# Transformer block: forgetting attention, gated recurrence and gated feed-forward network

A Trainium2 kernel in raw Bass, and a series of changes to it. Each change is traced through the code, then its result is given.

The kernel normalises the input, projects it, runs eight pairs of attention heads beside a gated linear recurrence, projects their joined output, adds the residual and ends with a convolved, gated feed-forward part. Each weight unit is split into a high part by ScalarE (`w_hi`) and a remainder by the Vector engine (`w_lo`) in two slots, and PE multiplies the parts into PSUM banks. The first pair is unrolled as `pair(0, False)` and the rest run as `pair(p, True)` in a loop on ScalarE, the Vector engine and PE, with the tail of one pair's attention placed inside the next pair. Pool sets up constants, stores the cumulative forget sums through `negc_d` and takes a share of the elementwise work. All order between engines comes from hand-written semaphore counts, and `Chain` orders dependent Vector instructions through `dve_chain`.

## The inputs

The reference program's inputs, by name, type and shape:

~~~text
x: float32 [1, 512, 2048]
norm_mix_pre: float32 [1, 2048]
w_in: float32 [1, 2048, 5136]
b_forget: float32 [1, 16]
conv_rnn_w: float32 [1, 4, 1024]
conv_rnn_b: float32 [1, 1024]
w_rg_a: float32 [1, 16, 64, 64]
b_rg_a: float32 [1, 1024]
w_rg_x: float32 [1, 16, 64, 64]
b_rg_x: float32 [1, 1024]
rg_lambda: float32 [1, 1024]
norm_attn_out: float32 [1, 1024]
norm_rnn_out: float32 [1, 1024]
w_out: float32 [1, 2048, 2048]
norm_mix_post: float32 [1, 2048]
norm_ffn_pre: float32 [1, 2048]
w_gate: float32 [1, 2048, 6144]
w_up: float32 [1, 2048, 6144]
conv_ffn_w: float32 [1, 3, 6144]
conv_ffn_b: float32 [1, 6144]
w_down: float32 [1, 6144, 2048]
norm_ffn_post: float32 [1, 2048]
~~~

## The kernel

This version passes the check below. Parts that the changes do not touch are left out, as marked.

~~~python
from contextlib import ExitStack
import concourse.bass as bass
from concourse import mybir
F32 = mybir.dt.float32
F32R = mybir.dt.float32r
ALU = mybir.AluOpType
ACT = mybir.ActivationFunctionType
AXX = mybir.AxisListType.X
P = 128
S = 512
D = 2048
KT = D // P
DA = 1024
NP = DA // P
HD = 64
RG_C = 8.0
FF = 3 * D
FT = FF // P
QT = S // P
UK = 8
UW = UK * P
EPS = 1e-6
SCALE = HD ** -0.5
NEG = -1e30
PER_PAIR = 10
U_MIX = 2
U_OUT = U_MIX + PER_PAIR * NP
U_FF = U_OUT + 2 * KT
U_DOWN = U_FF + 4 * FT
GROUPS = 4
PER_GROUP = FT // 2
NU = U_DOWN + GROUPS * PER_GROUP
COLS = {}
# ... lines 34 to 38 left out
    _n += _w
NPAR = _n
S_SEGS = [(3, 0, 0, 0), (2, 1, 0, 512), (0, 1, 384, 896), (1, 2, 0, 1024)]
S_COL = {q: c for q, _, _, c in S_SEGS}
T_SEGS = [(0, 0, 0, 0), (1, 1, 0, 512), (3, 1, 384, 896), (2, 2, 0, 1024)]
T_COL = {j: c for j, _, _, c in T_SEGS}
T_BANKS = [(0, 512), (512, 512), (1024, 256)]
CAUSAL = 1280
X_CHUNKS = ((0, 1), (1, 4), (4, 8), (8, 10), (10, 12), (12, 14), (14, KT))
Y_ORDER = (0, 8, 1, 2, 9, 3, 10, 4, 11, 5, 12, 6, 13, 14, 7, 15)
Y_POOL = (8, 9, 10, 11, 12, 13, 14)
Y_VECTOR = tuple(k for k in range(KT) if k not in Y_POOL)
AFTER_Y = KT + len(Y_VECTOR)
OUT_POOL = 5
LOG1P = [1.0 / n for n in (15, 13, 11, 9, 7, 5, 3)]
def word(t):
    return t.bitcast(F32)
def at_least(eng, sem, value):
    if isinstance(value, int) and value <= 0:
        return
    eng.wait_ge(sem, value)
class Chain:
    def __init__(self, eng, sem):
        self.eng, self.sem, self.base, self.n = eng, sem, 0, 0
    def __call__(self, instruction):
        self.n += 1
        instruction.then_inc(self.sem, 1)
        self.eng.wait_ge(self.sem, self.base + self.n)
    def loop(self, i, links):
        self.start, self.links = self.base + self.n, links
        self.base, self.n = self.start + i * links, 0
    def end_loop(self, rounds):
        assert self.n == self.links, self.n
        self.base, self.n = self.start + rounds * self.links, 0
def block_kernel(nc, xT, par_d, weights, gate_w, out):
    negc_d = nc.dram_tensor("negc", [2 * NP, S], F32, kind="Internal").ap()
    x1_d = nc.dram_tensor("x1_spill", [P, KT, S], F32, kind="Internal").ap()
    with ExitStack() as ctx:
        def sb_in(stack, name, shape, dt=F32):
            return stack.enter_context(nc.sbuf_tensor(name, [P, *shape], dt))
        def sb(name, shape, dt=F32):
            return sb_in(ctx, name, shape, dt)
        def sem(name):
            return ctx.enter_context(nc.semaphore(name))
# ... lines 83 to 94 left out
        banks = [ctx.enter_context(nc.psum_tensor(f"bank{i}", [P, S], F32)) for i in range(8)]
        PJ, SB, PT = banks[0:2], banks[2:5], banks[5:8]
        DOWN_BANKS = (banks[4:8], banks[0:4])
# ... lines 98 to 122 left out
        q_lo = sb_in(mix, "q_lo", [S], F32R)
        k_hi = sb_in(mix, "k_hi", [S], F32R)
        k_lo = sb_in(mix, "k_lo", [S], F32R)
        v_hi = sb_in(mix, "v_hi", [QT, P], F32R)
        v_lo = sb_in(mix, "v_lo", [QT, P], F32R)
        pt_hi = [sb_in(mix, f"pt_hi{e}", [CAUSAL], F32R) for e in range(2)]
        pt_lo = [sb_in(mix, f"pt_lo{e}", [CAUSAL], F32R) for e in range(2)]
        sm = sb_in(mix, "sm", [CAUSAL])
        negc = sb_in(mix, "negc_sb", [2, S])
        gw = sb_in(mix, "gw", [2, P])
        gw_hi = sb_in(mix, "gw_hi", [2, P], F32R)
        gw_lo = sb_in(mix, "gw_lo", [2, P], F32R)
        stats = sb_in(mix, "stats", [3, QT])
        lam4 = sb_in(mix, "lam4", [NP])
        lam8 = sb_in(mix, "lam8", [NP])
        lt = sb_in(mix, "lt", [6, NP])
        mask = sb_in(mix, "mask", [P])
        acc_b = sb_in(mix, "acc_b", [S])
        mix.close()
# ... lines 142 to 157 left out
        h_hi = (sb_in(ffn, "h_hi0", [2 * S], F32R), h_hi1)
        h_lo = (sb_in(ffn, "h_lo0", [2 * S], F32R), h_lo1)
        ffn.close()
        tail = ExitStack()
        yd_last = sb_in(tail, "yd_last", [4, S])
        sq_last = sb_in(tail, "sq_last", [4, S])
        tail.close()
        names = """par_landed hi_done split_done unit_used consts_set zeros_set
            act_hi_done act_split rnn_split sq_done sq_added sq_added_b sums_cleared sum_done std_done rms_set
            f_taken f_negabs f_exp negc_ready negc_stored negc_landed lam_negabs lam_exp lam_ready
            gw_landed gw_hi_done gw_split q_taken q_hi_done q_split k_taken k_hi_done k_split
            v_taken vt_done v_hi_done v_split x_taken xc_done xc_hi_done xc_split g_taken gel_done
            qk_done s_taken max_done exp_done probs_ready pt_done pt_hi_done pt_split pv_done ya_taken
            gates_done gates_taken gate_funcs yr_done ysq_done ynorm_ready y_scaled wo_taken o_done osq_done osum_ready
            res_landed og_scaled x1_done x1_stored x1_landed x1sq_done x1sum_ready x1sum_b_ready
            gate_taken conv_done gelu_done up_taken h_done h_hi_done h_split
            wd_taken wdsq_done wdsum_ready yd_last_done diag_done spread_done yd_scaled yd_scaled_b out_ready out_ready_b stored dve_chain""".split()
        (par_landed, hi_done, split_done, unit_used, consts_set, zeros_set,
         act_hi_done, act_split, rnn_split, sq_done, sq_added, sq_added_b, sums_cleared, sum_done, std_done, rms_set,
         f_taken, f_negabs, f_exp, negc_ready, negc_stored, negc_landed, lam_negabs, lam_exp, lam_ready,
         gw_landed, gw_hi_done, gw_split, q_taken, q_hi_done, q_split, k_taken, k_hi_done, k_split,
         v_taken, vt_done, v_hi_done, v_split, x_taken, xc_done, xc_hi_done, xc_split, g_taken, gel_done,
         qk_done, s_taken, max_done, exp_done, probs_ready, pt_done, pt_hi_done, pt_split, pv_done, ya_taken,
         gates_done, gates_taken, gate_funcs, yr_done, ysq_done, ynorm_ready, y_scaled, wo_taken, o_done, osq_done, osum_ready,
         res_landed, og_scaled, x1_done, x1_stored, x1_landed, x1sq_done, x1sum_ready, x1sum_b_ready,
         gate_taken, conv_done, gelu_done, up_taken, h_done, h_hi_done, h_split,
         wd_taken, wdsq_done, wdsum_ready, yd_last_done, diag_done, spread_done, yd_scaled, yd_scaled_b,
         out_ready, out_ready_b, stored, dve_chain) = [sem(n) for n in names]
        x_landed = [sem(f"x_landed{c}") for c in range(len(X_CHUNKS))]
        raw_landed = [sem(f"raw_landed{s}") for s in range(2)]
        def col(name, i=0):
            c = COLS[name] + i
            return par[:, c:c + 1] if isinstance(c, int) else par[:, bass.ds(c, 1)]
        def tile_of(t, i, part=slice(0, P)):
            return t[part, i] if isinstance(i, int) else t[part, bass.ds(i, 1), :].rearrange("p a s -> p (a s)")
        def two_tiles(t, ku):
            return t[:, bass.ds(ku * 2, 2), :].rearrange("p a s -> p (a s)")
        def one_col(t, i):
            return t[:, i:i + 1] if isinstance(i, int) else t[:, bass.ds(i, 1)]
        def flat(t):
            return t[:].rearrange("p a s -> p (a s)")
        def yd_tile(k):
            return yd[:, k] if k < KT - 4 else yd_last[:, k - (KT - 4)]
# ... lines 201 to 222 left out
        def _(pool):
            pool.dma_start(gw[:], gate_w[0]).then_inc(gw_landed, 16)
            pool.memset(eps[:], EPS)
            pool.memset(ones[:], 1.0).then_inc(consts_set, 1)
            pool.memset(ident[:], 0.0).then_inc(zeros_set, 1)
            pool.memset(mask[:], 0.0).then_inc(zeros_set, 1)
            pool.memset(xr[:, 0:4], 0.0).then_inc(zeros_set, 1)
            pool.memset(acc[:], 0.0).then_inc(zeros_set, 1)
            pool.memset(acc_b[:], 0.0).then_inc(zeros_set, 1)
            pool.wait_ge(zeros_set, 5)
            pool.affine_select(out=ident[:], in_=ident[:], compare_op=ALU.not_equal, fill=1.0, base=0,
                               pattern=[[-1, P]], channel_multiplier=1).then_inc(consts_set, 1)
            pool.affine_select(out=mask[:], in_=mask[:], compare_op=ALU.is_ge, fill=NEG, base=0,
                               pattern=[[-1, P]], channel_multiplier=1).then_inc(consts_set, 1)
            for i in range(KT // 2):
                pool.wait_ge(sq_done, 2 * i + 2)
                at_least(pool, sq_added, i)
                pool.tensor_tensor(acc[:], acc[:], x_sb[:, 2 * i + 1], ALU.add).then_inc(sq_added, 1)
            pool.wait_ge(sum_done, 1)
            pool.memset(acc[:], 0.0).then_inc(sums_cleared, 1)
            pool.memset(acc_b[:], 0.0).then_inc(sums_cleared, 1)
            pool.wait_ge(negc_ready, 1)
            pool.dma_start(negc_d, tt[0:2 * NP]).then_inc(negc_stored, 16)
            pool.wait_ge(negc_stored, 16)
            pool.dma_start(negc[:], negc_d[0:2].partition_broadcast(P)).then_inc(negc_landed, 16)
            with pool.Fori(1, NP) as p:
                pool.wait_ge(gw_split, p)
                pool.dma_start(gw[:], gate_w[bass.ds(p, 1)].rearrange("a p m n -> p (a m) n")).then_inc(gw_landed, 16)
                pool.wait_ge(s_taken, p * 6)
                pool.dma_start(negc[:], negc_d[bass.ds(p * 2, 2)].partition_broadcast(P)).then_inc(negc_landed, 16)
            pool.wait_ge(ysq_done, 2 * (NP - 1))
            for k in Y_POOL:
                pool.tensor_scalar(y_t[:, k], y_t[:, k], col("g_y", k), None, ALU.mult).then_inc(y_scaled, 1)
            for k in Y_POOL:
                pool.wait_ge(act_hi_done, KT + Y_ORDER.index(k) + 1)
                pool.tensor_tensor(act_lo[:, k], y_t[:, k], word(act_hi[:, k]), ALU.subtract).then_inc(rnn_split, 1)
            pool.wait_ge(ynorm_ready, 2)
            pool.wait_ge(act_split, AFTER_Y)
            for k in range(KT):
                pool.wait_ge(unit_used, U_OUT + k)
                pool.dma_start(x1[:, k], xT[:, k]).then_inc(res_landed, 16)
            pool.wait_ge(rms_set, 4)
            with pool.Fori(0, KT) as k:
                pool.tensor_tensor(tile_of(og, k), tile_of(og, k), rms[:], ALU.mult).then_inc(og_scaled, 1)
            for k in range(1, KT // 2):
                pool.wait_ge(x1sq_done, k + 1)
                at_least(pool, x1sum_ready, k - 1)
                pool.tensor_tensor(acc[:], og[:, 0] if k == 1 else acc[:], og[:, k], ALU.add).then_inc(x1sum_ready, 1)
            pool.wait_ge(x1_stored, 16 * KT)
            for k in range(KT):
                pool.wait_ge(unit_used, U_DOWN + k)
                pool.dma_start(x1_back[:, k], x1_d[:, k]).then_inc(x1_landed, 16)
            pool.wait_ge(x1_landed, 16 * KT)
            pool.wait_ge(wdsum_ready, 1)
            pool.wait_ge(rms_set, 6)
            for k in range(OUT_POOL + 1):
                if k < OUT_POOL:
                    pool.tensor_tensor(yd[:, k], yd[:, k], rms[:], ALU.mult).then_inc(yd_scaled_b, 1)
                if k:
                    pool.wait_ge(yd_scaled_b, k)
# ... lines 283 to 285 left out
        def _(act):
            def split(u, s):
                act.wait_ge(raw_landed[s], (u - s) * 8 + 16)
                at_least(act, unit_used, u - 1)
                act.activation(w_hi[:, s], raw[:, s], ACT.Copy).then_inc(hi_done, 1)
            def split_h(n, s, ku):
                if s or not isinstance(n, int) or n:
                    act.wait_ge(unit_used, n + (U_DOWN - 1))
                act.activation(h_hi[s][:], two_tiles(h_t, ku), ACT.Copy).then_inc(h_hi_done, 1)
            def root(n, bank, dst, width=D):
                act.wait_ge(sum_done, n)
                act.activation(dst, bank[:], ACT.Sqrt, scale=1.0 / width, bias=eps[:, 0:1]).then_inc(std_done, 1)
# ... lines 298 to 303 left out
            def pt_his(n, e):
                for b, (c, w) in enumerate(T_BANKS):
                    act.wait_ge(pt_done, n * 3 + (b + 1))
                    act.activation(pt_hi[e][:, c:c + w], PT[b][:, 0:w], ACT.Copy).then_inc(pt_hi_done, 1)
            def exps(n):
                for i, (qt, _, _, c) in enumerate(S_SEGS):
                    act.wait_ge(max_done, n * 4 + (i + 1))
                    seg = sm[:, c:c + P * (qt + 1)]
                    act.activation(seg, seg, ACT.Exp, bias=stats[:, 0, i:i + 1],
                                   accum_out=stats[:, 1, i:i + 1]).then_inc(exp_done, 1)
            def gates(p):
                act.wait_ge(gates_done, p)
                act.activation(rg[:], SB[1][:], ACT.Sigmoid, bias=col("b_a", p - 1)).then_inc(gates_taken, 1)
                act.activation(ig[:], SB[2][:], ACT.Sigmoid, bias=col("b_x", p - 1)).then_inc(gates_taken, 1)
            def gate_functions(p):
                act.wait_ge(gates_taken, p * 2)
                act.activation(tt[:], rg[:], ACT.Tanh, scale=one_col(lam4, p - 1)).then_inc(gate_funcs, 1)
                act.activation(ae[:], rg[:], ACT.Exp, scale=one_col(lam8, p - 1)).then_inc(gate_funcs, 1)
                act.wait_ge(gate_funcs, p * 3 - 1)
                act.activation(st[:], tt[:], ACT.Sqrt).then_inc(gate_funcs, 1)
            def v_his(p):
                act.wait_ge(vt_done, p)
                act.activation(flat(v_hi), PJ[1][:], ACT.Copy).then_inc(v_hi_done, 1)
# ... lines 327 to 331 left out
            def pair(p, prev):
                u = p * PER_PAIR + U_MIX
                split(u + 1, 1)
                if not prev:
                    x_squares(4, 10)
                if prev:
                    gates(p)
                    pt_his(p * 2 - 1, 1)
                split(u + 2, 0)
                if prev:
                    v_his(p)
                    gate_functions(p)
                else:
                    x_squares(10, KT)
                split(u + 3, 1)
                if not prev:
                    root(1, SB[2], std)
                if not prev:
                    split(u + 4, 0)
                    act.wait_ge(f_negabs, 1)
                    act.activation(w1[0:2 * NP], w1[0:2 * NP], ACT.Exp).then_inc(f_exp, 1)
                act.wait_ge(q_taken, p + 1)
                act.activation(q_hi[:], ev[:], ACT.Copy).then_inc(q_hi_done, 1)
                if prev:
                    split(u + 4, 0)
                split(u + 5, 1)
                if prev:
                    y_squares(p)
                act.wait_ge(k_taken, p + 1)
                act.activation(k_hi[:], ev[:], ACT.Copy).then_inc(k_hi_done, 1)
                act.wait_ge(gw_landed, p * 16 + 16)
                act.activation(gw_hi[:], gw[:], ACT.Copy).then_inc(gw_hi_done, 1)
                split(u + 6, 0)
                split(u + 7, 1)
                exps(p * 2)
                split(u + 8, 0)
                act.wait_ge(xc_done, p + 1)
                act.activation(xc_hi[:], xc[:], ACT.Copy).then_inc(xc_hi_done, 1)
                split(u + 9, 1)
                pt_his(p * 2, 0)
                exps(p * 2 + 1)
                split(u + 10, 0)
                act.wait_ge(g_taken, p + 1)
                act.activation(gel[:], ev[:], ACT.Gelu_apprx_tanh).then_inc(gel_done, 1)
            act.wait_ge(consts_set, 1)
            act.wait_ge(par_landed, 16)
            split(0, 0)
            for c, (k0, k1) in enumerate(X_CHUNKS):
                act.wait_ge(x_landed[c], 16)
                for k in range(k0, k1):
                    act.activation(act_hi[:, k], x_sb[:, k], ACT.Copy, scale=col("g_pre", k)).then_inc(act_hi_done, 1)
                    if k == UK - 2:
                        split(1, 1)
            def x_squares(k0, k1):
                for k in range(k0, k1):
                    act.wait_ge(act_split, k + 1)
                    act.activation(x_sb[:, k], x_sb[:, k], ACT.Square).then_inc(sq_done, 1)
            act.wait_ge(lam_negabs, 1)
            act.activation(lt[:, 1], lt[:, 0], ACT.Exp).then_inc(lam_exp, 1)
            split(2, 0)
            x_squares(0, 4)
            pair(0, False)
            act.wait_ge(lam_ready, 1)
            with act.Fori(1, NP) as p:
                pair(p, True)
            def y_hi(k):
                if k in Y_POOL:
                    act.wait_ge(y_scaled, Y_POOL.index(k) + 1)
                    act.activation(act_hi[:, k], y_t[:, k], ACT.Copy).then_inc(act_hi_done, 1)
                else:
                    act.activation(act_hi[:, k], y_t[:, k], ACT.Copy, scale=col("g_y", k)).then_inc(act_hi_done, 1)
            pt_his(2 * NP - 1, 1)
            v_his(NP)
            gates(NP)
            act.wait_ge(unit_used, U_OUT)
            for k in Y_ORDER[:5]:
                y_hi(k)
            gate_functions(NP)
            for k in Y_ORDER[5:14]:
                y_hi(k)
            act.wait_ge(ya_taken, 2 * NP)
            y_hi(NP - 1)
            split(U_OUT + 1, 1)
            act.wait_ge(yr_done, NP)
            y_hi(KT - 1)
            y_squares(NP)
            split(U_OUT + 2, 0)
            split(U_OUT + 3, 1)
            root(2, SB[2], rms_a[:], DA)
            root(3, PT[2], rms_b[:], DA)
            def out_square(t):
                act.wait_ge(o_done, t + 1)
                act.activation(sq[:, 0], o1[:], ACT.Square).then_inc(osq_done, 1)
# ... lines 425 to 433 left out
            with act.Fori(0, KT) as k:
                act.wait_ge(x1_done, k + 1)
                act.activation(tile_of(act_hi, k), tile_of(x1, k), ACT.Copy, scale=col("g_ffn", k)).then_inc(
                    act_hi_done, 1)
                act.activation(tile_of(og, k), tile_of(x1, k), ACT.Square).then_inc(x1sq_done, 1)
                act.dma_start(tile_of(x1_d, k), tile_of(x1, k)).then_inc(x1_stored, 16)
            def gelu_gate(j):
                act.wait_ge(conv_done, j + 1)
                act.activation(cv[:], cv[:], ACT.Gelu_apprx_tanh).then_inc(gelu_done, 1)
# ... lines 443 to 461 left out
            def both(n, s, ku):
                split(n + U_DOWN, s)
                split_h(n, s, ku)
# ... lines 465 to 491 left out
        def _(dve):
            chain = Chain(dve, dve_chain)
            def split(u, s):
                dve.wait_ge(hi_done, u + 1)
                dve.tensor_tensor(w_lo[:, s], raw[:, s], word(w_hi[:, s]), ALU.subtract).then_inc(split_done, 1)
# ... lines 497 to 508 left out
            def invert_columns():
                dve.wait_ge(std_done, 4)
                chain(dve.reciprocal(cols[:, 1], cols[:, 0]))
                shape = [P, QT, P]
                dve.tensor_tensor(sq[:, 0].rearrange("p (a b) -> p a b", a=QT),
                                  ident[:].unsqueeze(1).broadcast_to(shape),
                                  cols[:, 1].unsqueeze(2).broadcast_to(shape), ALU.mult).then_inc(diag_done, 1)
# ... lines 516 to 526 left out
            def lambda_terms():
                chain(dve.tensor_scalar(lt[:, 5], lam, -1.0, 0.0, ALU.mult, ALU.max))
                dve.wait_ge(lam_exp, 1)
                log1p_ratio(lt[:, 1], lt[:, 2], lt[:, 3])
                log1p_series(lt[:, 2], lt[:, 3], lt[:, 4])
                chain(dve.scalar_tensor_tensor(out=lt[:, 4], in0=lt[:, 4], scalar=2.0, in1=lt[:, 5], op0=ALU.mult,
                                               op1=ALU.add))
                dve.tensor_scalar(lam4[:], lt[:, 4], RG_C / 2, None, ALU.mult)
                dve.tensor_scalar(lam8[:], lt[:, 4], -RG_C, None, ALU.mult).then_inc(lam_ready, 1)
            H = 2 * NP
            def forget_logits():
                dve.tensor_tensor(v_t[0:H], PJ[0][0:H], rms[0:H], ALU.mult).then_inc(f_taken, 1)
                split(U_MIX + 4, 0)
                dve.wait_ge(f_taken, 1)
                chain(dve.tensor_scalar(v_t[0:H], v_t[0:H], par[0:H, COLS["b_forget"]:COLS["b_forget"] + 1], None,
                                        ALU.add))
                dve.scalar_tensor_tensor(out=w1[0:H], in0=v_t[0:H], scalar=-1.0, in1=v_t[0:H], op0=ALU.mult,
                                         op1=ALU.min).then_inc(f_negabs, 1)
            def forget_ratio():
                dve.wait_ge(f_exp, 1)
                log1p_ratio(w1[0:H], w2[0:H], rg[0:H])
            def forget_series():
                log1p_series(w2[0:H], rg[0:H], ig[0:H])
            def forget_sums():
                chain(dve.memset(st[0:H], 1.0))
                chain(dve.tensor_scalar(v_t[0:H], v_t[0:H], 0.0, None, ALU.min))
                chain(dve.scalar_tensor_tensor(out=v_t[0:H], in0=ig[0:H], scalar=-2.0, in1=v_t[0:H], op0=ALU.mult,
                                               op1=ALU.add))
                dve.tensor_tensor_scan(tt[0:H], st[0:H], v_t[0:H], 0.0, ALU.mult, ALU.subtract).then_inc(
                    negc_ready, 1)
            def pt_los(n, e):
                for b, (c, w) in enumerate(T_BANKS):
                    dve.wait_ge(pt_hi_done, n * 3 + (b + 1))
                    dve.tensor_tensor(pt_lo[e][:, c:c + w], PT[b][:, 0:w], word(pt_hi[e][:, c:c + w]),
                                      ALU.subtract).then_inc(pt_split, 1)
            def logits(n, e, p):
                if e == 0:
                    dve.wait_ge(negc_landed, p * 16 + 16)
                for i, (qt, b, bc, c) in enumerate(S_SEGS):
                    w = P * (qt + 1)
                    dve.wait_ge(qk_done, n * 3 + (b + 1))
                    ins = dve.scalar_tensor_tensor(out=sm[:, c:c + w], in0=SB[b][:, bc:bc + w], scalar=SCALE,
                                                   in1=negc[:, e, 0:w], op0=ALU.mult, op1=ALU.add)
                    if i == 1:
                        chain(ins)
                    else:
                        ins.then_inc(s_taken, 1)
                        dve.wait_ge(s_taken, n * 3 + (b + 1))
                    diag = sm[:, c + w - P:c + w]
                    chain(dve.tensor_tensor(diag, diag, mask[:], ALU.add))
                    dve.tensor_reduce(stats[:, 0, i:i + 1], sm[:, c:c + w], AXX, ALU.max, negate=True).then_inc(
                        max_done, 1)
            def probabilities(n):
                dve.wait_ge(exp_done, n * 4 + 4)
                chain(dve.reciprocal(stats[:, 2], stats[:, 1]))
                for i, (qt, _, _, c) in enumerate(S_SEGS):
                    seg = sm[:, c:c + P * (qt + 1)]
                    ins = dve.tensor_scalar(seg, seg, stats[:, 2, i:i + 1], None, ALU.mult)
                ins.then_inc(probs_ready, 1)
            def v_out(p):
                dve.wait_ge(unit_used, p * PER_PAIR + U_MIX)
                dve.tensor_tensor(v_t[:], PJ[0][:], rms[:], ALU.mult).then_inc(v_taken, 1)
            def v_los(p):
                dve.wait_ge(v_hi_done, p)
                dve.tensor_tensor(flat(v_lo), PJ[1][:], word(flat(v_hi)), ALU.subtract).then_inc(v_split, 1)
            def decay(p):
                dve.wait_ge(gate_funcs, p * 3 - 1)
                chain(dve.scalar_tensor_tensor(out=w1[:], in0=ae[:], scalar=1.0, in1=tt[:], op0=ALU.add,
                                               op1=ALU.mult))
                chain(dve.tensor_scalar(w2[:], w1[:], -1.0, 1.0, ALU.mult, ALU.add))
                chain(dve.scalar_tensor_tensor(out=ae[:], in0=tt[:], scalar=0.5, in1=ae[:], op0=ALU.is_ge,
                                               op1=ALU.mult))
                chain(dve.scalar_tensor_tensor(out=w2[:], in0=tt[:], scalar=0.5, in1=w2[:], op0=ALU.is_lt,
                                               op1=ALU.mult))
                chain(dve.tensor_tensor(ae[:], ae[:], w2[:], ALU.add))
            def recurrence(p):
                dve.wait_ge(gate_funcs, p * 3)
                chain(dve.scalar_tensor_tensor(out=w2[:], in0=ae[:], scalar=1.0, in1=st[:], op0=ALU.add,
                                               op1=ALU.mult))
                chain(dve.memset(w2[:, 0:1], 1.0))
                chain(dve.tensor_tensor(w2[:], w2[:], ig[:], ALU.mult))
                chain(dve.tensor_tensor(w1[:], w2[:], xc[:], ALU.mult))
                chain(dve.tensor_tensor_scan(w2[:], ae[:], w1[:], 0.0, ALU.mult, ALU.add))
                dve.wait_ge(gel_done, p)
                dve.tensor_tensor(tile_of(y_t, p + (NP - 1)), w2[:], gel[:], ALU.mult).then_inc(yr_done, 1)
            def attention_out(p):
                for e in range(2):
                    dve.wait_ge(pv_done, p * 2 - 1 + e)
                    h = slice(HD * e, HD * e + HD)
                    dve.tensor_copy(tile_of(y_t, p - 1, h), PJ[e][h, :]).then_inc(ya_taken, 1)
            def add_squares(p, last=False):
                for e, a in enumerate((acc, acc_b)):
                    dve.wait_ge(ysq_done, p * 2 - 1 + e)
                    ins = dve.tensor_tensor(a[:], a[:], sq[:, e], ALU.add)
                    ins.then_inc(ynorm_ready, 1) if last else chain(ins)
            def pair(p, prev):
                u = p * PER_PAIR + U_MIX
# ... lines 624 to 636 left out
                if not prev:
                    invert_root(1, rms[:], std)
                    forget_logits()
                dve.wait_ge(unit_used, u + 2)
                dve.tensor_tensor(ev[:], SB[0][:], rms[:], ALU.mult).then_inc(q_taken, 1)
                if prev:
                    attention_out(p)
                dve.wait_ge(q_hi_done, p + 1)
                dve.tensor_tensor(q_lo[:], ev[:], word(q_hi[:]), ALU.subtract).then_inc(q_split, 1)
                if prev:
                    split(u + 4, 0)
                    recurrence(p)
                split(u + 5, 1)
                if not prev:
                    forget_ratio()
                dve.wait_ge(unit_used, u + 4)
                dve.tensor_tensor(ev[:], SB[1][:], rms[:], ALU.mult).then_inc(k_taken, 1)
                dve.wait_ge(k_hi_done, p + 1)
                dve.tensor_tensor(k_lo[:], ev[:], word(k_hi[:]), ALU.subtract).then_inc(k_split, 1)
                dve.wait_ge(gw_hi_done, p + 1)
                dve.tensor_tensor(gw_lo[:], gw[:], word(gw_hi[:]), ALU.subtract).then_inc(gw_split, 1)
                if prev:
                    add_squares(p)
                split(u + 6, 0)
                if not prev:
                    forget_series()
                    forget_sums()
                split(u + 7, 1)
                logits(p * 2, 0, p)
                probabilities(p * 2)
                split(u + 8, 0)
                dve.wait_ge(unit_used, u + 6)
                dve.tensor_tensor(xr[:, 4:], PJ[0][:], rms[:], ALU.mult).then_inc(x_taken, 1)
                dve.wait_ge(x_taken, p + 1)
                chain(dve.tensor_scalar(xc[:], xr[:, 4:4 + S], col("conv_w", p + 3 * NP), col("conv_b", p), ALU.mult,
                                        ALU.add))
                for tap in (2, 1, 0):
                    ins = dve.scalar_tensor_tensor(out=xc[:], in0=xr[:, 1 + tap:1 + tap + S],
                                                   scalar=col("conv_w", p + tap * NP), in1=xc[:], op0=ALU.mult,
                                                   op1=ALU.add)
                    chain(ins) if tap else ins.then_inc(xc_done, 1)
                dve.wait_ge(xc_hi_done, p + 1)
                dve.tensor_tensor(xc_lo[:], xc[:], word(xc_hi[:]), ALU.subtract).then_inc(xc_split, 1)
                if not prev:
                    lambda_terms()
                split(u + 9, 1)
                dve.wait_ge(unit_used, u + 8)
                dve.tensor_tensor(ev[:], PJ[1][:], rms[:], ALU.mult).then_inc(g_taken, 1)
                logits(p * 2 + 1, 1, p)
                pt_los(p * 2, 0)
# ... lines 687 to 689 left out
            dve.scalar_tensor_tensor(out=lt[:, 0], in0=lam, scalar=-1.0, in1=lam, op0=ALU.mult,
                                     op1=ALU.min).then_inc(lam_negabs, 1)
            split(0, 0)
            for k in range(KT):
                lo_of_scaled(k, x_sb, "g_pre", k)
                if k == UK - 2:
                    split(1, 1)
            def add_x_squares(k0, k1):
                for k in range(k0, k1, 2):
                    dve.wait_ge(sq_done, k + 1)
                    dve.tensor_tensor(acc_b[:], acc_b[:], x_sb[:, k], ALU.add).then_inc(sq_added_b, 1)
                    dve.wait_ge(sq_added_b, k // 2 + 1)
            split(2, 0)
            dve.wait_ge(zeros_set, 5)
            add_x_squares(0, 4)
            dve.wait_ge(consts_set, 3)
            pair(0, False)
            dve.wait_ge(sums_cleared, 2)
            with dve.Fori(1, NP) as p:
                chain.loop(p - 1, 5 + 5 + 2 + 5 + 1 + 3 + 5 + 1)
                pair(p, True)
                chain.end_loop(NP - 1)
            def y_lo(k):
                dve.wait_ge(act_hi_done, KT + Y_ORDER.index(k) + 1)
                dve.scalar_tensor_tensor(out=act_lo[:, k], in0=y_t[:, k], scalar=col("g_y", k), in1=word(act_hi[:, k]),
                                         op0=ALU.mult, op1=ALU.subtract).then_inc(act_split, 1)
            v_out(NP)
            pt_los(2 * NP - 1, 1)
            v_los(NP)
            for k in range(3):
                y_lo(k)
            decay(NP)
            for k in range(3, NP - 1):
                y_lo(k)
            attention_out(NP)
            y_lo(NP - 1)
            split(U_OUT + 1, 1)
            recurrence(NP)
            y_lo(KT - 1)
            add_squares(NP, True)
            split(U_OUT + 2, 0)
            split(U_OUT + 3, 1)
            invert_root(2, rms_a[:], rms_a[:])
            invert_root(3, rms_b[:], rms_b[:])
            chain(dve.memset(acc[:], 0.0))
            def out_tile(t, s, after_taken=None):
                first, second = ((SB[0], SB[1]), (PT[0], PT[1]))[s]
                dve.wait_ge(unit_used, t * 2 + (U_OUT + 2))
                chain(dve.tensor_tensor(o1[:], first[:], rms_a[:], ALU.mult))
                dve.tensor_tensor(o2[:], second[:], rms_b[:], ALU.mult).then_inc(wo_taken, 1)
# ... lines 740 to 746 left out
                ins = dve.tensor_tensor(acc[:], acc[:], sq[:, 0], ALU.add)
                ins.then_inc(osum_ready, 1) if isinstance(t, int) and t == KT - 1 else chain(ins)
            out_tile(0, 0, lambda: split(U_OUT + 4, 0))
            with dve.Fori(1, KT // 2) as i:
# ... lines 751 to 754 left out
                split(i * 4 + (U_OUT + 3), 1)
                out_tile(i * 2, 0)
                split(i * 4 + (U_OUT + 4), 0)
                chain.end_loop(KT // 2 - 1)
            out_tile(KT - 1, 1)
            split(U_FF + 1, 1)
            invert_columns()
            dve.wait_ge(res_landed, 16 * KT)
            def x1_tile(k):
                dve.wait_ge(og_scaled, k + 1)
                dve.tensor_tensor(tile_of(x1, k), tile_of(x1, k), tile_of(og, k), ALU.add).then_inc(x1_done, 1)
            x1_tile(0)
            with dve.Fori(1, KT) as k:
                x1_tile(k)
                dve.wait_ge(x1_done, k)
                lo_of_scaled(k - 1, x1, "g_ffn", k + (2 * KT - 1))
            dve.wait_ge(x1_done, KT)
            lo_of_scaled(KT - 1, x1, "g_ffn", 3 * KT - 1)
            def gate_tile(j, bank=PJ[0]):
                dve.wait_ge(unit_used, j * 4 + (U_FF + 2))
                dve.tensor_tensor(gb[:, 2:], bank[:], rms[:], ALU.mult).then_inc(gate_taken, 1)
                dve.wait_ge(gate_taken, j + 1)
                chain(dve.tensor_scalar(cv[:], gb[:, 2:2 + S], col("ffn_w", j + 2 * FT), col("ffn_b", j), ALU.mult,
# ... lines 778 to 780 left out
                dve.scalar_tensor_tensor(out=cv[:], in0=gb[:, 0:S], scalar=col("ffn_w", j), in1=cv[:],
                                         op0=ALU.mult, op1=ALU.add).then_inc(conv_done, 1)
            def up_tile(j, bank=PJ[1]):
                h = tile_of(h_t, j)
                dve.wait_ge(unit_used, j * 4 + (U_FF + 4))
                dve.tensor_tensor(h, bank[:], rms[:], ALU.mult).then_inc(up_taken, 1)
                dve.wait_ge(up_taken, j + 1)
                dve.wait_ge(gelu_done, j + 1)
                dve.tensor_tensor(h, h, cv[:], ALU.mult).then_inc(h_done, 1)
            split(U_FF + 2, 0)
            for k in range(KT // 2 + 1, KT):
# ... lines 792 to 794 left out
                ins = dve.tensor_tensor(rms_a[:], og[:, k - 1] if k == KT // 2 + 1 else rms_a[:], og[:, k], ALU.add)
                chain(ins) if k < KT - 1 else ins.then_inc(x1sum_b_ready, 1)
            split(U_FF + 4, 0)
            invert_root(5, rms[:], std)
# ... lines 799 to 863 left out
        def _(pe):
# ... lines 865 to 869 left out
            def w_tile(s, c):
                return w_hi[:, s, c * P:c * P + P], w_lo[:, s, c * P:c * P + P]
            def unit(u, s, half, bank, start, stop, each=None, middle=None):
                pe.wait_ge(split_done, u + 1)
                for i in range(UK):
                    k = half * UK + i
                    if each:
                        each(k)
                    if middle and i == UK // 2:
                        middle()
                    last = product(bank[:], w_tile(s, i), (act_hi[:, k], act_lo[:, k]),
                                   start and i == 0, stop and i == UK - 1)
                last.then_inc(unit_used, 1)
            def tile(u, bank, between=None, middle=None, middle2=None):
                unit(u, 0, 0, bank, True, False, middle=middle)
                if between:
                    between()
                unit(u + 1, 1, 1, bank, False, True, middle=middle2)
# ... lines 888 to 898 left out
            def scores(n, e):
                h = slice(HD * e, HD * e + HD)
                for i, (qt, b, bc, _) in enumerate(S_SEGS):
                    q = slice(P * qt, P * qt + P)
                    keys = slice(0, P * (qt + 1))
                    last = product(SB[b][:, bc:bc + P * (qt + 1)], (q_hi[h, q], q_lo[h, q]),
                                   (k_hi[h, keys], k_lo[h, keys]), True, True)
                    if i != 1:
                        last.then_inc(qk_done, 1)
            def transposes(n, e):
                pe.wait_ge(probs_ready, n + 1)
                at_least(pe, pt_split, n * 3)
                for i, (j, b, bc, _) in enumerate(T_SEGS):
                    for qt in range(j, QT):
                        c = S_COL[qt] + P * j
                        last = pe.transpose(PT[b][:, bc + P * (qt - j):bc + P * (qt - j) + P], sm[:, c:c + P],
                                            ident[:])
                    if i != 1:
                        last.then_inc(pt_done, 1)
            def values(n, e):
                pe.wait_ge(pt_split, n * 3 + 3)
                for j in range(QT):
                    w = P * (QT - j)
                    pt = slice(T_COL[j], T_COL[j] + w)
                    last = product(PJ[e][:, P * j:S], (v_hi[:, j], v_lo[:, j]), (pt_hi[e][:, pt], pt_lo[e][:, pt]),
                                   j == 0, j == QT - 1)
                last.then_inc(pv_done, 1)
            def v_transposes(p):
                pe.wait_ge(v_taken, p)
                pe.wait_ge(g_taken, p)
                for j in range(QT):
                    last = pe.transpose(PJ[1][:, P * j:P * j + P], v_t[:, P * j:P * j + P], ident[:])
                last.then_inc(vt_done, 1)
            def attention_rest(p):
                pe.wait_ge(v_split, p)
                values(p * 2 - 2, 0)
                values(p * 2 - 1, 1)
            def pair(p, prev):
                u = p * PER_PAIR + U_MIX
                if prev:
                    pe.wait_ge(s_taken, p * 6)
                    tile(u, SB[0], lambda: v_transposes(p), lambda: transposes(p * 2 - 1, 1))
                else:
                    tile(u, SB[0])
                if prev:
                    attention_rest(p)
                    pe.wait_ge(gates_taken, p * 2)
                def x_sum():
                    pe.wait_ge(sq_added, KT // 2)
                    pe.wait_ge(sq_added_b, KT // 2)
                    channel_sum(SB[2], acc[:], acc_b[:])
                tile(u + 2, SB[1], middle=None if prev else x_sum)
                if prev:
                    pe.wait_ge(ya_taken, p * 2 - 1)
                else:
                    pe.wait_ge(f_taken, 1)
                tile(u + 4, PJ[0])
                pe.wait_ge(q_split, p + 1)
                pe.wait_ge(k_split, p + 1)
                scores(p * 2, 0)
                if prev:
                    pe.wait_ge(ya_taken, p * 2)
                tile(u + 6, PJ[1])
                transposes(p * 2, 0)
                pe.wait_ge(s_taken, p * 6 + 3)
                scores(p * 2 + 1, 1)
                pe.wait_ge(x_taken, p + 1)
                tile(u + 8, PJ[0])
                pe.wait_ge(s_taken, p * 6 + 6)
                pe.wait_ge(gw_split, p + 1)
                pe.wait_ge(xc_split, p + 1)
                for g in range(2):
                    last = product(SB[1 + g][:], (gw_hi[:, g], gw_lo[:, g]), (xc_hi[:], xc_lo[:]), True, True)
                last.then_inc(gates_done, 1)
            def after_split(n):
                return lambda k: pe.wait_ge(act_split, n + k + 1)
            unit(0, 0, 0, PJ[0], True, False, after_split(0))
            unit(1, 1, 1, PJ[0], False, True, after_split(0))
            pe.wait_ge(consts_set, 3)
            pair(0, False)
            with pe.Fori(1, NP) as p:
                pair(p, True)
            transposes(2 * NP - 1, 1)
            v_transposes(NP)
            attention_rest(NP)
            def y_split(k):
                if k in Y_POOL:
                    pe.wait_ge(rnn_split, Y_POOL.index(k) + 1)
                else:
                    pe.wait_ge(act_split, KT + Y_VECTOR.index(k) + 1)
            def out_tile(t, s, first=False):
                u = t * 2 + U_OUT
# ... lines 991 to 1049 left out
def kernel(x, norm_mix_pre, w_in, b_forget, conv_rnn_w, conv_rnn_b, w_rg_a, b_rg_a, w_rg_x, b_rg_x, rg_lambda,
# ... lines 1051 to 1055 left out
    def tiles(v):
        return np.asarray(v).reshape(-1, P).T
# ... lines 1058 to 1068 left out
    def units(w):
        w = np.asarray(w)
        return w.reshape(2, UK, P, -1, P).transpose(3, 0, 2, 1, 4).reshape(-1, 2, P, UW)
# ... lines 1072 to 1090 left out
    aps = [nc.dram_tensor(n, a.shape, F32, kind="ExternalInput").ap() for n, a in arrays.items()]
    out = nc.dram_tensor("out", (P, KT, S), F32, kind="ExternalOutput").ap()
# ... lines 1093 to 1097 left out
~~~

## The check

Each version is built for the chip and then run in the instruction-level simulator with its race detector on. The run must end, and the outputs must be finite and agree with the reference within bounds. A version can fail by a data race (a PSUM bank conflict among them), a semaphore race, a deadlock, NaN or inf, wrong values, a read of memory that it has not written, or a refusal by the build. The simulator fills memory that was never written with NaN and refuses most reads of bytes that still belong to an earlier tile.

## Change 1, to the kernel above

This one passes the check and is taken as given; a later change starts from it.

~~~diff
--- before.py
+++ after.py
@@ -164,7 +164,7 @@
         tail.close()
         names = """par_landed hi_done split_done unit_used consts_set zeros_set
             act_hi_done act_split rnn_split sq_done sq_added sq_added_b sums_cleared sum_done std_done rms_set
-            f_taken f_negabs f_exp negc_ready negc_stored negc_landed lam_negabs lam_exp lam_ready
+            f_taken f_negabs f_exp negc_ready negc_stored negc_spread negc_copied negc_landed lam_negabs lam_exp lam_ready
             gw_landed gw_hi_done gw_split q_taken q_hi_done q_split k_taken k_hi_done k_split
             v_taken vt_done v_hi_done v_split x_taken xc_done xc_hi_done xc_split g_taken gel_done
             qk_done s_taken max_done exp_done probs_ready pt_done pt_hi_done pt_split pv_done ya_taken
@@ -174,7 +174,7 @@
             wd_taken wdsq_done wdsum_ready yd_last_done diag_done spread_done yd_scaled yd_scaled_b out_ready out_ready_b stored dve_chain""".split()
         (par_landed, hi_done, split_done, unit_used, consts_set, zeros_set,
          act_hi_done, act_split, rnn_split, sq_done, sq_added, sq_added_b, sums_cleared, sum_done, std_done, rms_set,
-         f_taken, f_negabs, f_exp, negc_ready, negc_stored, negc_landed, lam_negabs, lam_exp, lam_ready,
+         f_taken, f_negabs, f_exp, negc_ready, negc_stored, negc_spread, negc_copied, negc_landed, lam_negabs, lam_exp, lam_ready,
          gw_landed, gw_hi_done, gw_split, q_taken, q_hi_done, q_split, k_taken, k_hi_done, k_split,
          v_taken, vt_done, v_hi_done, v_split, x_taken, xc_done, xc_hi_done, xc_split, g_taken, gel_done,
          qk_done, s_taken, max_done, exp_done, probs_ready, pt_done, pt_hi_done, pt_split, pv_done, ya_taken,
~~~

## Change 2, to the kernel above

~~~diff
--- before.py
+++ after.py
@@ -646,9 +646,11 @@
                 if prev:
                     split(u + 4, 0)
                     recurrence(p)
+                else:
+                    forget_ratio()
                 split(u + 5, 1)
                 if not prev:
-                    forget_ratio()
+                    forget_series()
                 dve.wait_ge(unit_used, u + 4)
                 dve.tensor_tensor(ev[:], SB[1][:], rms[:], ALU.mult).then_inc(k_taken, 1)
                 dve.wait_ge(k_hi_done, p + 1)
@@ -657,10 +659,9 @@
                 dve.tensor_tensor(gw_lo[:], gw[:], word(gw_hi[:]), ALU.subtract).then_inc(gw_split, 1)
                 if prev:
                     add_squares(p)
+                else:
+                    forget_sums()
                 split(u + 6, 0)
-                if not prev:
-                    forget_series()
-                    forget_sums()
                 split(u + 7, 1)
                 logits(p * 2, 0, p)
                 probabilities(p * 2)
~~~

The change moves `forget_ratio`, `forget_series` and `forget_sums` to earlier points of the Vector engine's first `pair`, between other splits and the `k` and `gw` steps. Two things are to be checked: whether ScalarE can signal `f_exp` without needing any Vector work now placed behind `forget_ratio`, and whether `w2`, `rg`, `ig` and `v_t` keep their values across the steps now between the three calls.

In the first `pair` ScalarE runs `split(u + 4, 0)`, waits for `f_negabs`, makes the `f_exp` activation and only then waits for `q_taken`. On the Vector engine `forget_logits()` contains `split(U_MIX + 4, 0)`, which waits for `hi_done` 7, ScalarE's increment just before its `f_negabs` wait. Later, ahead of `forget_ratio()`, the Vector engine waits for `q_hi_done` 1, and ScalarE issues that copy behind `f_exp` on a queue that the Trainium skill's PSUM page calls strict FIFO. So `f_exp` depends on `f_negabs` and on no Vector step now behind `forget_ratio()`.

Between `forget_ratio()` and `forget_series()` stands `split(u + 5, 1)`, which writes `w_lo[:, 1]`. Between `forget_series()` and `forget_sums()` the Vector engine writes `ev`, `k_lo` and `gw_lo`. ScalarE writes `w_hi`, `k_hi` and `gw_hi` there; its writers of `rg` and `ig` in `gates` run under `if prev` in later pairs and once after the loop. `w2`, `rg`, `ig` and `v_t` therefore keep their values. `Chain` counts links as they are emitted, so the moved links still match, and `negc_ready` still precedes `logits(p * 2, 0, p)`.

Verdict: it passes the check.

Result: the version passed the check.

## Change 3, on top of change 1

This one passes the check and is taken as given; later changes start from it.

~~~diff
--- before.py
+++ after.py
@@ -45,8 +45,8 @@
 T_BANKS = [(0, 512), (512, 512), (1024, 256)]
 CAUSAL = 1280
 X_CHUNKS = ((0, 1), (1, 4), (4, 8), (8, 10), (10, 12), (12, 14), (14, KT))
-Y_ORDER = (0, 8, 1, 2, 9, 3, 10, 4, 11, 5, 12, 6, 13, 14, 7, 15)
-Y_POOL = (8, 9, 10, 11, 12, 13, 14)
+Y_ORDER = (0, 1, 2, 3, 4, 5, 6, 8, 9, 10, 11, 12, 13, 14, 7, 15)
+Y_POOL = (4, 5, 6, 8, 9, 10, 11, 12, 13, 14)
 Y_VECTOR = tuple(k for k in range(KT) if k not in Y_POOL)
 AFTER_Y = KT + len(Y_VECTOR)
 OUT_POOL = 5
@@ -129,6 +129,7 @@
         pt_lo = [sb_in(mix, f"pt_lo{e}", [CAUSAL], F32R) for e in range(2)]
         sm = sb_in(mix, "sm", [CAUSAL])
         negc = sb_in(mix, "negc_sb", [2, S])
+        pick = sb_in(mix, "pick", [2, P])
         gw = sb_in(mix, "gw", [2, P])
         gw_hi = sb_in(mix, "gw_hi", [2, P], F32R)
         gw_lo = sb_in(mix, "gw_lo", [2, P], F32R)
@@ -229,9 +230,13 @@
             pool.memset(xr[:, 0:4], 0.0).then_inc(zeros_set, 1)
             pool.memset(acc[:], 0.0).then_inc(zeros_set, 1)
             pool.memset(acc_b[:], 0.0).then_inc(zeros_set, 1)
-            pool.wait_ge(zeros_set, 5)
+            pool.memset(pick[:], 0.0).then_inc(zeros_set, 1)
+            pool.wait_ge(zeros_set, 6)
             pool.affine_select(out=ident[:], in_=ident[:], compare_op=ALU.not_equal, fill=1.0, base=0,
                                pattern=[[-1, P]], channel_multiplier=1).then_inc(consts_set, 1)
+            for e in range(2):
+                pool.affine_select(out=pick[:, e], in_=pick[:, e], compare_op=ALU.not_equal, fill=1.0, base=-e,
+                                   pattern=[[0, P]], channel_multiplier=1).then_inc(consts_set, 1)
             pool.affine_select(out=mask[:], in_=mask[:], compare_op=ALU.is_ge, fill=NEG, base=0,
                                pattern=[[-1, P]], channel_multiplier=1).then_inc(consts_set, 1)
             for i in range(KT // 2):
@@ -244,7 +249,6 @@
             pool.wait_ge(negc_ready, 1)
             pool.dma_start(negc_d, tt[0:2 * NP]).then_inc(negc_stored, 16)
             pool.wait_ge(negc_stored, 16)
-            pool.dma_start(negc[:], negc_d[0:2].partition_broadcast(P)).then_inc(negc_landed, 16)
             with pool.Fori(1, NP) as p:
                 pool.wait_ge(gw_split, p)
                 pool.dma_start(gw[:], gate_w[bass.ds(p, 1)].rearrange("a p m n -> p (a m) n")).then_inc(gw_landed, 16)
@@ -262,7 +266,7 @@
                 pool.wait_ge(unit_used, U_OUT + k)
                 pool.dma_start(x1[:, k], xT[:, k]).then_inc(res_landed, 16)
             pool.wait_ge(rms_set, 4)
-            with pool.Fori(0, KT) as k:
+            with pool.Fori(1, KT) as k:
                 pool.tensor_tensor(tile_of(og, k), tile_of(og, k), rms[:], ALU.mult).then_inc(og_scaled, 1)
             for k in range(1, KT // 2):
                 pool.wait_ge(x1sq_done, k + 1)
@@ -363,6 +367,10 @@
                 act.activation(gw_hi[:], gw[:], ACT.Copy).then_inc(gw_hi_done, 1)
                 split(u + 6, 0)
                 split(u + 7, 1)
+                if not prev:
+                    act.wait_ge(negc_spread, 1)
+                    for e in range(2):
+                        act.activation(negc[:, e], PT[e][:], ACT.Copy).then_inc(negc_copied, 1)
                 exps(p * 2)
                 split(u + 8, 0)
                 act.wait_ge(xc_done, p + 1)
@@ -392,6 +400,7 @@
             x_squares(0, 4)
             pair(0, False)
             act.wait_ge(lam_ready, 1)
+            act.wait_ge(negc_stored, 16)
             with act.Fori(1, NP) as p:
                 pair(p, True)
             def y_hi(k):
@@ -400,14 +409,16 @@
                     act.activation(act_hi[:, k], y_t[:, k], ACT.Copy).then_inc(act_hi_done, 1)
                 else:
                     act.activation(act_hi[:, k], y_t[:, k], ACT.Copy, scale=col("g_y", k)).then_inc(act_hi_done, 1)
+            act.wait_ge(unit_used, U_OUT)
+            for k in Y_ORDER[:3]:
+                y_hi(k)
             pt_his(2 * NP - 1, 1)
             v_his(NP)
             gates(NP)
-            act.wait_ge(unit_used, U_OUT)
-            for k in Y_ORDER[:5]:
+            for k in Y_ORDER[3:8]:
                 y_hi(k)
             gate_functions(NP)
-            for k in Y_ORDER[5:14]:
+            for k in Y_ORDER[8:14]:
                 y_hi(k)
             act.wait_ge(ya_taken, 2 * NP)
             y_hi(NP - 1)
@@ -561,7 +572,10 @@
                                       ALU.subtract).then_inc(pt_split, 1)
             def logits(n, e, p):
                 if e == 0:
-                    dve.wait_ge(negc_landed, p * 16 + 16)
+                    if isinstance(p, int):
+                        dve.wait_ge(negc_copied, 2)
+                    else:
+                        dve.wait_ge(negc_landed, p * 16)
                 for i, (qt, b, bc, c) in enumerate(S_SEGS):
                     w = P * (qt + 1)
                     dve.wait_ge(qk_done, n * 3 + (b + 1))
@@ -716,11 +730,9 @@
             v_out(NP)
             pt_los(2 * NP - 1, 1)
             v_los(NP)
-            for k in range(3):
+            for k in Y_VECTOR[:-2]:
                 y_lo(k)
             decay(NP)
-            for k in range(3, NP - 1):
-                y_lo(k)
             attention_out(NP)
             y_lo(NP - 1)
             split(U_OUT + 1, 1)
@@ -761,8 +773,10 @@
             invert_columns()
             dve.wait_ge(res_landed, 16 * KT)
             def x1_tile(k):
-                dve.wait_ge(og_scaled, k + 1)
+                at_least(dve, og_scaled, k)
                 dve.tensor_tensor(tile_of(x1, k), tile_of(x1, k), tile_of(og, k), ALU.add).then_inc(x1_done, 1)
+            dve.wait_ge(rms_set, 4)
+            chain(dve.tensor_tensor(og[:, 0], og[:, 0], rms[:], ALU.mult))
             x1_tile(0)
             with dve.Fori(1, KT) as k:
                 x1_tile(k)
@@ -958,7 +972,12 @@
                 scores(p * 2, 0)
                 if prev:
                     pe.wait_ge(ya_taken, p * 2)
-                tile(u + 6, PJ[1])
+                def spread_negc():
+                    pe.wait_ge(negc_ready, 1)
+                    for e in range(2):
+                        last = pe.matmul(PT[e][:], pick[0:2 * NP, e], tt[0:2 * NP], start=True, stop=True)
+                    last.then_inc(negc_spread, 1)
+                tile(u + 6, PJ[1], middle2=None if prev else spread_negc)
                 transposes(p * 2, 0)
                 pe.wait_ge(s_taken, p * 6 + 3)
                 scores(p * 2 + 1, 1)
@@ -974,7 +993,7 @@
                 return lambda k: pe.wait_ge(act_split, n + k + 1)
             unit(0, 0, 0, PJ[0], True, False, after_split(0))
             unit(1, 1, 1, PJ[0], False, True, after_split(0))
-            pe.wait_ge(consts_set, 3)
+            pe.wait_ge(consts_set, 5)
             pair(0, False)
             with pe.Fori(1, NP) as p:
                 pair(p, True)
~~~

## Change 4, on top of change 3

~~~diff
--- before.py
+++ after.py
@@ -674,8 +674,9 @@
                 split(u + 6, 0)
                 if not prev:
                     forget_series()
+                split(u + 7, 1)
+                if not prev:
                     forget_sums()
-                split(u + 7, 1)
                 logits(p * 2, 0, p)
                 probabilities(p * 2)
                 split(u + 8, 0)
@@ -716,7 +717,7 @@
             split(2, 0)
             dve.wait_ge(zeros_set, 5)
             add_x_squares(0, 4)
-            dve.wait_ge(consts_set, 3)
+            dve.wait_ge(consts_set, 5)
             pair(0, False)
             dve.wait_ge(sums_cleared, 2)
             with dve.Fori(1, NP) as p:
@@ -730,9 +731,11 @@
             v_out(NP)
             pt_los(2 * NP - 1, 1)
             v_los(NP)
-            for k in Y_VECTOR[:-2]:
+            for k in range(3):
                 y_lo(k)
             decay(NP)
+            for k in range(3, NP - 1):
+                y_lo(k)
             attention_out(NP)
             y_lo(NP - 1)
             split(U_OUT + 1, 1)
@@ -773,10 +776,8 @@
             invert_columns()
             dve.wait_ge(res_landed, 16 * KT)
             def x1_tile(k):
-                at_least(dve, og_scaled, k)
+                dve.wait_ge(og_scaled, k + 1)
                 dve.tensor_tensor(tile_of(x1, k), tile_of(x1, k), tile_of(og, k), ALU.add).then_inc(x1_done, 1)
-            dve.wait_ge(rms_set, 4)
-            chain(dve.tensor_tensor(og[:, 0], og[:, 0], rms[:], ALU.mult))
             x1_tile(0)
             with dve.Fori(1, KT) as k:
                 x1_tile(k)
~~~

The change moves `forget_sums` behind `split(u + 7, 1)`, raises a `consts_set` wait to 5, and rewrites the Vector engine's `y_lo` loops and `x1_tile` scaling. Two things are to be checked: whether `y_lo` runs only for tiles in `Y_VECTOR`, matching the `act_split` counts, and whether `og_scaled` reaches `k + 1` for every tile, with `og[:, 0]` scaled before `x1_tile(0)`.

In the version it starts from, `Y_POOL` holds 4, 5, 6 and 8 to 14, so `Y_VECTOR` is (0, 1, 2, 3, 7, 15). The new loops call `y_lo` for 0 to 6, and 7 and 15 follow: nine `act_split` increments where `AFTER_Y` counts six. For 4, 5 and 6 Pool also writes `act_lo[:, k]` with its `ALU.subtract`. Both writers wait for the same `act_hi_done` count, `KT + Y_ORDER.index(k) + 1`. Through ScalarE's wait for `y_scaled` that count orders the Vector engine behind Pool's scaling of `y_t`, but the Vector engine waits for no `rnn_split`. The two writes of `act_lo[:, 4]` are unordered, which is a data race; `y_lo` would also apply `g_y` a second time.

Pool's scaling loop is `pool.Fori(1, KT)`, 15 increments of `og_scaled`. `x1_tile(15)` now waits for 16, which never comes, and nothing scales `og[:, 0]` any more. This second fault lies behind the output projection, so the race on `act_lo` is met first.

Verdict: it fails with a data race.

Result: the version failed with a data race.

~~~text
RaceCondition: Single-core race (core 0)
WRITE(act_lo) without proper synchronization with prior op WRITE(act_lo) which is Pool instruction #54, but this WRITE is only synchronized with Pool instructions through #47.
Prior Instruction I-192 :  PL TensorTensor wait:S[act_hi_done]>=21 out=[dt.float32r@act_lo_set+2048:[[8192, 128], [1, 512]]] in=[dt.float32@y_t_set+2048:[[8192, 128], [1, 512]], dt.float32@act_hi_set+2048:[[8192, 128], [1, 512]]] op=AluOpType.subtract  update:S[rnn_split]++1
[cut]
~~~

## Change 5, on top of change 3

~~~diff
--- before.py
+++ after.py
@@ -674,8 +674,9 @@
                 split(u + 6, 0)
                 if not prev:
                     forget_series()
+                split(u + 7, 1)
+                if not prev:
                     forget_sums()
-                split(u + 7, 1)
                 logits(p * 2, 0, p)
                 probabilities(p * 2)
                 split(u + 8, 0)
@@ -716,7 +717,7 @@
             split(2, 0)
             dve.wait_ge(zeros_set, 5)
             add_x_squares(0, 4)
-            dve.wait_ge(consts_set, 3)
+            dve.wait_ge(consts_set, 5)
             pair(0, False)
             dve.wait_ge(sums_cleared, 2)
             with dve.Fori(1, NP) as p:
~~~

The change moves `forget_sums` behind `split(u + 7, 1)` in the first `pair` and raises the Vector engine's `consts_set` wait from 3 to 5. Two things are to be checked: whether `negc_ready` can be signalled while PE waits for it inside `unit(u + 7, ...)`, with no Vector step before it needing later PE work, and whether Pool makes five `consts_set` increments without needing Vector work behind that wait.

With u = 2 in the first pair, PE waits for `negc_ready` halfway through unit 9, which starts at `split_done` 10. The Vector engine now runs `split(u + 7, 1)` first, which gives that count, and `forget_sums()` directly after it. The split needs `hi_done` 10; ScalarE's half needs `unit_used` 8, that is units 0 to 7, all ahead of `scores(p * 2, 0)` and unit 8 on PE. `forget_sums()` itself waits only on its own chain links, and the split in front of it writes only `w_lo[:, 1]`, so `ig` and `v_t` are intact. `negc_ready` therefore needs no PE work beyond unit 7, and `logits`, which waits for the copies behind `negc_spread`, comes later on the Vector queue.

Pool's five `consts_set` increments are `ones`, `ident`, two for `pick` and `mask`. The only wait before them is `pool.wait_ge(zeros_set, 6)`, served by six memsets of Pool itself. Pool's waits for `sq_done` and `sum_done` stand after them. The count of 5 therefore needs no Vector work, and the Vector engine passes into `pair(0, False)`.

Verdict: it passes the check.

Result: the version passed the check.
